# A change to a kernel

A Trainium2 kernel in raw Bass. Each change is traced through the code before it is run; then its result is given, and at the end why.

## The inputs

From the reference program:

~~~python
D_MODEL = 1024
BATCH = 1
SEQ = 512
DEPTH = 1
D_PLE = 256
RWKV_WIDTH = D_MODEL // 2
RWKV_HEAD = 64
RWKV_HEADS = RWKV_WIDTH // RWKV_HEAD
DECAY_LORA = 64
AAA_LORA = 64
GATE_LORA = 128
GN_EPS = RWKV_HEAD * 1e-5
DIFF_WIDTH = D_MODEL // 2
DIFF_HEADS = 4
DIFF_HEAD_DIM = DIFF_WIDTH // DIFF_HEADS // 2
SUBLN_EPS = 1e-5
Q_BLOCK = 128
D_FF = 4 * D_MODEL
NORM_EPS = 1e-6
RWKV_COLS = 3 * RWKV_WIDTH + DECAY_LORA + AAA_LORA + GATE_LORA
ATTN_COLS = 3 * DIFF_WIDTH
GATE_COLS = 2 * D_MODEL
IN_COLS = RWKV_COLS + ATTN_COLS + GATE_COLS
PLE_DIM = 256
EPS = 1e-6
GLA_HEADS = 4
GLA_DK = D_MODEL // 2 // GLA_HEADS
GLA_DV = D_MODEL // GLA_HEADS
GLA_RANK = 16
GLA_TAU = 16.0
GLA_CHUNK = 64
GLA_QK_W = GLA_HEADS * GLA_DK
GLA_V_W = GLA_HEADS * GLA_DV
ATT_GROUPS = ((128, 1), (512, 4), (2048, 16))
ATT_HEADS_PER_GROUP = 4
ATT_HEAD_DIM = 128
N_ATT_GROUPS = len(ATT_GROUPS)
N_ATT_HEADS = N_ATT_GROUPS * ATT_HEADS_PER_GROUP
ATT_W = ATT_HEADS_PER_GROUP * ATT_HEAD_DIM
def setup_inputs(seed=0):
    out = dict(first_inputs(seed))
    for name, value in second_inputs(seed + 1).items():
        if name != "x":
            out[name + "_2"] = value
    return out
def setup_inputs(seed=0):
    import zlib
    import numpy as np
    out = dict(_drawn_inputs(seed))
    spreads = {}
    factors = {'rwkv_w2': 8.0,
     'rwkv_a0': 3.804,
     'rwkv_a2': 4.272,
     'rwkv_k_k': 6.357,
     'rwkv_k_a': 3.326,
     'rwkv_lnx_w': 3.485,
     'rwkv_lnx_b': 8.0,
     'lam_k1': 2.745,
     'lam_k2': 4.305,
     'norm_ple_g': 7.851,
     'ln1_2': 4.016,
     'b_a_2': 3.345,
     'gla_gn_2': 22.068,
     'ln2_2': 12.078,
     'ln3_2': 200.0,
     'ln_f_2': 22.675,
     'p_2': 8.0,
     'w_pp_2': 8.0,
     'w_pg_2': 8.0,
     'rel_bias_2': 6.071}
    for name, (base, spread) in spreads.items():
        noise = np.random.default_rng([zlib.crc32(name.encode()), seed]).standard_normal(out[name].shape)
        drawn = base * np.exp(spread * noise) if base else spread * noise
        out[name] = jnp.asarray(drawn.astype(out[name].dtype))
    for name, factor in factors.items():
        out[name] = (out[name] * factor).astype(out[name].dtype)
    return out
~~~

## The kernel

This version passes the check below. Parts that the changes do not touch are left out, as marked.

~~~python
from contextlib import ExitStack
import numpy as np
import concourse.bass as bass
from concourse import mybir
F32 = mybir.dt.float32
F32R = mybir.dt.float32r
ALU = mybir.AluOpType
ACT = mybir.ActivationFunctionType
T = 512
NEG = -1.0e30
VECS = [("g_mix", 8), ("mu", 14), ("w0", 4), ("a0", 4), ("k_k", 4), ("k_a", 4), ("r_k", 4),
        ("lnx_w", 4), ("lnx_b", 4), ("subln", 1), ("g_mlp", 8), ("g_ple", 8), ("g_fin", 8),
# ... lines 13 to 52 left out
    def sig(self, *key):
        self.n += self.by
        if self.sem is None:
            assert key not in self.value, (self.name, key)
            self.value[key] = self.n
        assert self.value[key] == self.n, (self.name, key)
        return self.sem, self.by
    def at(self, *key):
        if any(isinstance(k, int) and k < 0 for k in key):
            return None
        if self.sem is None:
            return None
        return self.sem, self.value[key]
# ... lines 66 to 71 left out
        self.e, self.seen = e, {}
    def wait_ge(self, *marks):
        for m in marks:
            if m is not None and self.seen.get(id(m[0]), 0) < m[1]:
                self.seen[id(m[0])] = m[1]
                self.e.wait_ge(m[0], m[1])
# ... lines 78 to 91 left out
    for at in range(8 + skew):
# ... lines 93 to 109 left out
    at = {(0, 7): "evac", (1, 0): "sigmoid", (1, 1): "mult", (1, 2): "add", (1, 3): "square", (1, 4): "sum"}
# ... lines 111 to 124 left out
        for i, what in enumerate(("ga", "yg", "gb")):
# ... lines 126 to 131 left out
def due(base, j, k, at, lead=False):
# ... lines 133 to 181 left out
        for lev in range(1, 6):
# ... lines 183 to 191 left out
    at = [[] for _ in range(A_END + 1)]
# ... lines 193 to 202 left out
    for jj, rows in ((0, (174, 178, 181, 184)), (1, (196, 199, 202, 205))):
        put(f"f{jj}", *rows)
    seq = []
    for what, q, lev in core_steps():
# ... lines 207 to 225 left out
def build_kernel(nc, A):
    ctx = ExitStack()
    with ctx:
        def sb(name, cols, dt=F32, rows=128):
            return ctx.enter_context(nc.sbuf_tensor(name, [rows, cols], dt))
        def v3(a, n):
            return a.rearrange("p (a b) -> p a b", a=n)
        P = ctx.enter_context(nc.psum_tensor("P", [128, 8 * 512], F32))
        def bank(i):
            return P[:, 512 * i:512 * (i + 1)]
# ... lines 236 to 258 left out
        def cst(name):
            o, k = COFF[name]
            return CST[:, o:o + k]
# ... lines 262 to 275 left out
        FR, CO = (F0, F1), (C0, C1)
# ... lines 277 to 307 left out
        sizes = dict(kk=256, tmp=256, kp=256, ba=256, bon0=256, bon1=256, BK=512, BH=512, AR=512, G=1024, T=256, Q=256,
                     X=256, AX=512, W=256, VU=512, BT=512, QT=256)
# ... lines 310 to 319 left out
        rws = [slice(0, 64), slice(64, 128)]
        c64 = lambda v: v.rearrange("p j (c t) -> p j c t", c=2)
        jp4 = [(j, p) for j in range(2) for p in range(2)]
        jhp = [(j, p, h) for j in range(2) for h in range(2) for p in range(2)]
        class Pair:
            def __init__(self, jj):
                B_ = self.B = bufs[jj]
# ... lines 327 to 332 left out
                self.Gv = B_["G"].rearrange("p (h j c x t) -> p h j c x t", h=2, j=2, c=2, x=2)
                self.VU = B_["VU"].rearrange("p (j c n) -> p j c n", j=2, c=2)
                self.BT = B_["BT"].rearrange("p (j c n) -> p j c n", j=2, c=2)
                self.AX = v3(B_["AX"], 4)
                self.Tm, self.Qm, self.Xm, self.QT = B_["T"], B_["Q"], B_["X"], B_["QT"]
                self.Tm_h = self.Tm.rearrange("p (j h t) -> p j h t", j=2, h=2)
                self.Qm_h = self.Qm.rearrange("p (j h t) -> p j h t", j=2, h=2)
                self.TmD = self.Tm.rearrange("p (j c t) -> p j c t", j=2, c=2)
                self.XmD = self.Xm.rearrange("p (j c t) -> p j c t", j=2, c=2)
                self.QTD = self.QT.rearrange("p (j c t) -> p j c t", j=2, c=2)
                self.col = lambda n: vec(n)[:, js].unsqueeze(2).to_broadcast([128, 2, 128])
            def q(self, q):
                js, tk = self.js, slice(128 * q, 128 * q + 128)
                return Rf[:, js, tk], Kf[:, js, tk], Vf[:, js, tk], AAj[:, js, tk], \
# ... lines 347 to 355 stand in the diff
        KOF = [0, 512, 896, 1152]
        S = [AREN[:, 512 * 25 + 1280 * c:512 * 25 + 1280 * (c + 1)] for c in range(2)]
        PTD = AREN[:, 512 * 22:512 * 22 + 1280]
        BIAD, SQD, ROD = ar(30), ar(31), ar(32)
        QS, KS, KL = (arr(33), arr(34)), (arr(35), arr(36)), (arr(37), arr(40))
# ... lines 361 to 411 left out
        def tensor_program(e):
# ... lines 413 to 439 left out
            def dense():
# ... lines 441 to 455 left out
                for i, k in enumerate((4, 5, 6, 7, 0, 1, 2, 3)):
# ... lines 457 to 459 left out
                    if i == 7:
                        d.then_inc(*D.pe.sig("gate", 15))
# ... lines 462 to 561 left out
            def attention():
                for what, h, i, b in attn_steps():
                    VT = ar(20 + h % 2)
                    if what == "vt":
                        v = ar(14 + 3 * (h % 2) + 2)
                        w.wait_ge(dma("cst").at(0), D.dve.at("attn", 3 * h + 2), free.get(b))
                        for kb in range(4):
                            d = e.transpose(bank(b)[:, 128 * kb:128 * kb + 128], v[:, 128 * kb:128 * kb + 128], ident)
                        d.then_inc(*AT.pe.sig("vt", h))
# ... lines 571 to 595 left out
                    if what == "ss":
                        w.wait_ge(AT.act.at("sq", h), free.get(b))
                        e.matmul(bank(b), cst("ones"), SQD, start=True, stop=True).then_inc(*AT.pe.sig("ss", h))
# ... lines 599 to 615 left out
            def front(jj):
                F, p_ = FR[jj], pairs[jj]
                for q in range(4):
# ... lines 619 to 621 left out
                    e.matmul(bank(b)[:, 0:256], cst("bones"), p_.B["tmp"], start=True, stop=True).then_inc(
                        *F.pe.sig("ss", q))
                    free[b] = F.dve.at("max", q)
                    yield
                    yield
                    yield
            def core(jj, wide=False):
                C, F, p_ = CO[jj], FR[jj], pairs[jj]
                B_, AR, BK, BH, Gv, VU, BT, AX = p_.B, p_.AR, p_.BK, p_.BH, p_.Gv, p_.VU, p_.BT, p_.AX
# ... lines 631 to 637 stand in the diff
                def state(c, b):
                    sv = v3(ST[c % 4], 2)
                    o = take(b, C.dve.at("M", c // 2, 1), R.pool.at("s0", jj) if c == 0 else C.dve.at("st", c))
                    for j in range(2):
                        for h in range(2):
                            d = e.matmul(v3(o[:, 0:128], 2)[rws[h], j, :], kj(Tm, j, c % 2, h), sv[rws[h], j, :],
# ... lines 644 to 646 left out
                def mean(q, b):
                    o = take(b, C.act.at("y", q))
                    e.matmul(o[:, 0:256], cst("bones"), B_["W"], start=True, stop=True).then_inc(*C.pe.sig("mu", q))
                    free[b] = C.dve.at("yc", q)
                def variance(q, b):
                    o = take(b, C.act.at("ysq", q))
                    e.matmul(o[:, 0:256], cst("bones"), B_["ba"], start=True, stop=True).then_inc(*C.pe.sig("var", q))
                    free[b] = C.act.at("yln", q)
                def gate(q, b):
                    o = take(b, R.act.at("sg"), dma("g2").at(0))
                    for j in range(2):
                        d = e.matmul(v3(o[:, 0:256], 2)[:, j, :], G2[:, 128 * (2 * jj + j):128 * (2 * jj + j) + 128],
                                     GD[:, 128 * q:128 * q + 128], start=True, stop=True)
                    d.then_inc(*C.pe.sig("g2", q))
                    free[b] = C.dve.at("oa", q)
# ... lines 662 to 692 stand in the diff
                        o2 = v3(bank(b1)[:, 0:256], 2)
                        for j, p in jp4:
                            for h in range(2):
                                d = e.matmul(o2[rws[h], j, 64 * p:64 * p + 64], VU[:, j, p, 64 * h:64 * h + 64],
                                             Gu(slice(0, 128), j, p, h, 1), start=False, stop=(j, p) == (1, 1))
                        d.then_inc(*C.pe.sig("out", q))
                        free[b1] = C.act.at("y", q)
                for what, q, lev in core_steps():
                    _, _, Vq, _, _, _ = p_.q(q)
# ... lines 702 to 705 left out
                    if what == "G":
                        o = [take((b0, b1)[h], F.dve.at("b", q), F.dve.at("a", q), F.pool.at("r", q)) for h in range(2)]
                        for j, p in jp4:
                            for h in range(2):
                                d = e.matmul(v3(o[h], 4)[:, 2 * j + p, :], BK[rws[h], j, 2 * p:2 * p + 2, :],
                                             AR[rws[h], j, :, p, :], start=True, stop=True)
                                if (j, p) == (1, 1):
                                    d.then_inc(*C.pe.sig("g", q, h))
                        for h in range(2):
                            free[(b0, b1)[h]] = C.dve.at("gm", q, h)
                    if what == "T":
                        for h in range(2):
                            o = take((b0, b1)[h])
                            for j, p in jp4:
                                d = e.matmul(v3(o[:, 0:128], 2)[rws[p], j, :], AR[rws[h], j, 0, p, :],
                                             BK[rws[h], j, 3 * p, :], start=True, stop=True)
# ... lines 722 to 763 stand in the diff
                            xj = o[:, 0:256].rearrange("p (x j t) -> p x j t", x=2, j=2)
                            for j in range(2):
                                for h in range(2):
                                    e.matmul(xj[rws[h], 0, j, :], th(B_["W"], j, p, h),
                                             BT[rws[p], j, p, 64 * h:64 * h + 64], start=True, stop=True)
                            for j in range(2):
                                for h in range(2):
                                    d = e.matmul(xj[rws[h], 1, j, :], th(B_["W"], j, p, h), Gu(rws[p], j, p, h, 1),
                                                 start=True, stop=True)
                            d.then_inc(*C.pe.sig("m", q, p))
                            free[(b0, b1)[p]] = C.dve.at("QT", q, p)
                    if what == "N":
                        o = take(b0, C.act.at("U", q, 1))
# ... lines 777 to 814 left out
            def gla():
                ring = (2, 3, 6, 7)
                i = [0]
                def take(*marks):
                    b = ring[i[0] % 4]
                    i[0] += 1
                    w.wait_ge(*marks, free.get(b))
                    return b, bank(b)
                for h in range(4):
# ... lines 824 to 831 left out
                    for t in range(2):
# ... lines 833 to 837 left out
                        d.then_inc(*G.pe.sig("vt", h, t))
# ... lines 839 to 855 left out
                    for c in range(7):
                        tb, p = divmod(c, 2)
                        b, o = take(G.act.at("kt", h), G.act.at("vt", h, 1))
                        e.matmul(o[:, 0:256], gKTv[rws[p], tb, :], gVT[rws[p], tb, :], start=True, stop=True).then_inc(
# ... lines 860 to 877 left out
                    e.matmul(o, cst("ones"), gSQ[0], start=True, stop=True).then_inc(*G.pe.sig("ss", h))
                    free[b] = G.act.at("ln", h)
                    yield
            def dilated():
                i = [0]
                def take(*marks):
                    b = dil_bank(i[0])
                    i[0] += 1
                    w.wait_ge(*marks, free.get(b))
                    return b, bank(b)
                for n in range(12):
# ... lines 889 to 894 left out
                    d.then_inc(*L.pe.sig("vt", n))
# ... lines 896 to 964 left out
        def scalar_program(e):
            w = Port(e)
            def whi(n):
                w.wait_ge(raw(n), tile_done(n - NSPL))
                e.activation(WHI[n % NSPL][:, :], RAW[n % NRAW][:, :], ACT.Copy).then_inc(*D.act.sig("whi", n))
# ... lines 970 to 981 left out
            def norm_hi(N_):
# ... lines 983 to 986 left out
                e.activation(arr(tmps[0]), ar(acc), ACT.Copy).then_inc(*N.act.sig("hi", N_))
# ... lines 988 to 992 left out
            def hi(name, j, to, xs, *ready, **kw):
                w.wait_ge(*ready)
                e.activation(to[0], xs, ACT.Copy, **kw).then_inc(*D.act.sig(name, j))
            def begin():
                e.preload_act_table_set("natural_log_exp_and_others")
                w.wait_ge(dma("first").at(0))
                e.activation(WHI[0][:, 0:512], RAW[0][:, 0:512], ACT.Copy).then_inc(*D.act.sig("whi0"))
                for j in range(8):
# ... lines 1001 to 1003 left out
                    if j == 3:
                        w.wait_ge(raw(0))
                        e.activation(WHI[0][:, 512:1024], RAW[0][:, 512:1024], ACT.Copy).then_inc(*D.act.sig("whi", 0))
# ... lines 1007 to 1010 left out
            def dense():
                for j, k in lead2(12, 6):
# ... lines 1013 to 1015 left out
                    if (j, k) == (2, 1):
                        w.wait_ge(N.dve.at("n1", 8))
                        e.activation(arr(9), ar(38), ACT.Copy).then_inc(*N.act.sig("hi", "n1"))
# ... lines 1019 to 1092 left out
                for j, k in plain(16):
                    ahead(T_GL, j, k)
                    if (j, k) == (0, 4):
                        w.wait_ge(D.dve.at("ha", 0))
                        e.activation(HAP[0], HA[0:16, :], ACT.Copy).then_inc(*G.act.sig("ha"))
# ... lines 1098 to 1132 left out
                for j, k in last_rows():
# ... lines 1134 to 1139 left out
                    for i, at in gate_steps(j, k, 5):
# ... lines 1141 to 1144 left out
                        if at == "hi":
                            w.wait_ge(D.dve.at("x3b", i))
                            square("n8", i, ar(XB + i))
                            e.activation(ar(8 + i), ar(XB + i), ACT.Copy, scale=vec("ln_f", i)).then_inc(
# ... lines 1149 to 1156 left out
            def last_tile(t, half, at):
# ... lines 1158 to 1164 left out
                if at == "square":
# ... lines 1166 to 1168 left out
                    e.activation(ar(8 + t)[:, cs], xs, ACT.Copy, scale=vec("ln_f", t)).then_inc(
# ... lines 1170 to 1193 left out
            def embed_row(name, base, r, to):
# ... lines 1195 to 1197 left out
                if k == 1:
                    w.wait_ge(D.pe.at(name, i), dma(f"pw{i % 4}").at(i - 4) if name == "emb2" else None)
                    b = (4, 5, 6, 7, 0, 1, 2, 3)[i] if name == "emb2" else i % 4
                    e.activation(to(i), bank(b), ACT.Copy).then_inc(*D.act.sig(name, i))
# ... lines 1202 to 1205 left out
            def mlp(f, base, n2, h3, g_next, n3):
                H1 = f + "1"
                for q in range(4):
# ... lines 1209 to 1223 left out
                    for j, k in plain(8):
                        ahead(base + 16 * q + 8, j, k)
                        if q == 0 and k == 7:
                            w.wait_ge(D.pe.at(f + "2", 0, j))
                            e.activation(ar(22 + j), bank((0, 1, 2, 3)[j % 4]), ACT.Copy).then_inc(
# ... lines 1229 to 1235 left out
            def attention():
                for what, h, i, b in attn_steps():
                    if what == "vt":
                        q, k = ar(14 + 3 * (h % 2)), ar(14 + 3 * (h % 2) + 1)
                        w.wait_ge(AT.pe.at("vt", h))
                        e.activation(ar(20 + h % 2), bank(b), ACT.Copy).then_inc(*AT.act.sig("vt", h))
                        w.wait_ge(D.dve.at("attn", 3 * h + 1), AT.pe.at("qk", h - 1, 1, 3))
                        for c in range(2):
                            own, other = rws[c], rws[1 - c]
                            e.activation(QS[c][own], q[own], ACT.Copy).then_inc(*AT.act.sig("q", h, c))
                            e.activation(KS[c][own], k[own], ACT.Copy).then_inc(*AT.act.sig("k", h, c))
                            e.activation(KS[c][other], k[own], ACT.Copy).then_inc(*AT.act.sig("kx", h, c))
# ... lines 1248 to 1255 left out
                    if what == "pt":
                        n = 512 - 128 * i
                        w.wait_ge(AT.pe.at("pt", h, i), AT.pe.at("pv", h - 1))
                        e.activation(PTD[:, KOF[i]:KOF[i] + n], bank(b)[:, 0:n], ACT.Copy).then_inc(
                            *AT.act.sig("pt", h, i))
                    if what == "pv":
                        w.wait_ge(AT.pe.at("pv", h))
                        e.activation(ar(57 + h), bank(b), ACT.Copy).then_inc(*AT.act.sig("o", h))
# ... lines 1264 to 1291 left out
            def front(jj):
                F, p_ = FR[jj], pairs[jj]
                tmp = p_.B["tmp"]
                for q in range(4):
                    w.wait_ge(F.dve.at("kk", q), CO[jj].pe.at("bon", q - 1))
                    e.activation(tmp, p_.B["kk"], ACT.Square).then_inc(*F.act.sig("sq", q))
# ... lines 1298 to 1300 left out
                    w.wait_ge(F.act.at("ln", q))
                    e.activation(tmp, tmp, ACT.Exp, scale=-0.5).then_inc(*F.act.sig("rs", q))
                    yield
                    yield
                    yield
# ... lines 1306 to 1312 stand in the diff
                def root(q, o):
                    w.wait_ge(C.pe.at("var", q))
                    e.activation(B_["ba"], o[:, 0:256], ACT.Ln, scale=1.0 / 64, bias=EPSG).then_inc(*C.act.sig("yln", q))
                    w.wait_ge(C.act.at("yln", q))
                    e.activation(B_["ba"], B_["ba"], ACT.Exp, scale=-0.5).then_inc(*C.act.sig("yrs", q))
# ... lines 1318 to 1331 stand in the diff
                        yield
                        continue
# ... lines 1334 to 1350 stand in the diff
                        e.activation(p_.Xm, o0[:, 0:256], ACT.Copy).then_inc(*C.act.sig("N", q))
                    if what == "O":
                        w.wait_ge(C.pe.at("out", q))
                        e.activation(B_["W"], o1[:, 0:256], ACT.Copy).then_inc(*C.act.sig("y", q))
                    if what == "E" and lev == 0:
                        squares(3)
                    if what == "E" and lev == 1:
                        root(3, o1)
# ... lines 1359 to 1378 left out
            def biases():
                yield
                w.wait_ge(dma("rel").at(0), D.pe.at("emb", 7))
                e.activation(RBH[0:97], RB[0:97, 0:12], ACT.Copy).then_inc(*B.act.sig("rel", 0))
                e.activation(RBP[0:64], RB[0:64, 0:12], ACT.Copy).then_inc(*B.act.sig("rel", 1))
                w.wait_ge(dma("oneh").at(0), D.dve.at("HO", 7))
                for g, (wd, at, _) in enumerate(BIASES):
                    e.activation(OHP[g][0:97], OH[0:97, at:at + wd], ACT.Copy).then_inc(*B.act.sig("oneh", g))
# ... lines 1387 to 1396 left out
                e.activation(WA2P[0], WA2[0:16, :], ACT.Copy).then_inc(*B.act.sig("wa2"))
                yield
            def gla():
                i = [0]
                def take():
                    i[0] += 1
                    return bank((2, 3, 6, 7)[(i[0] - 1) % 4])
                ONE = cst("ones")[:, 0:1]
                for h in range(4):
# ... lines 1406 to 1419 left out
                    for t in range(2):
                        o = take()
                        w.wait_ge(G.pe.at("vt", h, t), G.pe.at("o", h - 1, 1))
                        e.activation(gVT[:, 2 * t:2 * t + 2, :], v3(o, 2), ACT.Copy).then_inc(*G.act.sig("vt", h, t))
# ... lines 1424 to 1426 left out
                    e.activation(gKT, o, ACT.Copy).then_inc(*G.act.sig("kt", h))
# ... lines 1428 to 1430 left out
                    for c in range(7):
                        o = take()
                        if c == 0:
                            w.wait_ge(G.pe.at("kv", h, 0), G.pe.at("o", h - 1, 1), dma("pw2").at(6))
                            e.activation(gST[:, 1, :], o[:, 0:256], ACT.Copy).then_inc(*G.act.sig("s", h))
# ... lines 1436 to 1446 left out
            def dilated():
                i = [0]
                def take():
                    i[0] += 1
                    return bank(dil_bank(i[0] - 1))
                for n in range(12):
# ... lines 1453 to 1456 left out
                    w.wait_ge(L.pe.at("vt", n), L.pe.at("pv", n - 1))
                    e.activation(dVT, o, ACT.Copy).then_inc(*L.act.sig("vt", n))
# ... lines 1459 to 1471 left out
                    for t in range(2 if g == 0 else 1):
# ... lines 1473 to 1475 left out
                        e.activation(dPT[:, 512 * t:512 * t + wd], o[:, 0:wd], ACT.Copy).then_inc(
# ... lines 1477 to 1480 left out
                    e.activation(perm(ar(n), g), inord(o, g), ACT.Copy).then_inc(*L.act.sig("og", n))
                    yield
                for g in range(3):
                    o = take()
                    w.wait_ge(L.pe.at("l", g), L.pe.at("qk", 11, 0))
                    e.activation(perm(dL[:, g, :], g), inord(o[0:4, :], g), ACT.Copy).then_inc(*L.act.sig("l", g))
# ... lines 1487 to 1493 left out
                for g in range(3):
                    e.activation(dLS[g][0], dL[:, g, :], ACT.Copy).then_inc(*L.act.sig("ls", g))
# ... lines 1496 to 1505 left out
            def ht_hi(h):
                w.wait_ge(L.pool.at("ht", h))
                e.activation(HT[h][0], ar(h), ACT.Copy).then_inc(*L.act.sig("HT", h))
# ... lines 1509 to 1511 left out
        def vector_program(e):
            w = Port(e)
            def mul(out, a, b):
                return e.tensor_tensor(out, a, b, ALU.mult)
            def add(out, a, b):
                return e.tensor_tensor(out, a, b, ALU.add)
# ... lines 1518 to 1566 left out
            def dense():
# ... lines 1568 to 1600 left out
                for j, k in list(plain(16))[3:]:
                    ahead(T_GA, j, k)
                    if k == 7:
                        if j < 15:
                            w.wait_ge(D.pe.at("gate", j), dma(f"g{j % 2}").at(j - 2), D.dve.at("rwkv", 13))
                            mul(usl[j % 2][:, 1:513], bank(j % 2), RS).then_inc(*D.dve.sig("gate", j))
                    if j == 15 and k > 3:
                        lo("HO", k, hblk(k), ar(53 + k), g=subg)
                    if (j, k) == (15, 7):
                        w.wait_ge(D.pe.at("gate", 15), dma("g1").at(13))
                        mul(usl[1][:, 1:513], bank(1), RS).then_inc(*D.dve.sig("gate", 15))
# ... lines 1612 to 1768 left out
            def result(half, i, n):
                cs = slice(256 * half, 256 * half + 256)
                y = v3(ar(8, 8), 8)[:, i:n, cs]
                w.wait_ge(N.act.at("rs", "n8", half), D.act.at("xg", n - 1, half) if n > 5 else D.act.at("xg", n - 1))
                mul(y, y, ar(6)[:, cs].unsqueeze(1).to_broadcast([128, n - i, 256])).then_inc(*D.dve.sig("y", half, n))
# ... lines 1774 to 1858 left out
            def attention():
                for what, h, i, b in attn_steps():
                    if what == "vt":
                        q, k = ar(14 + 3 * (h % 2)), ar(14 + 3 * (h % 2) + 1)
                        w.wait_ge(dma("cst").at(0), AT.dve.at("max", h - 1, 1, 3))
                        e.tensor_scalar(BIAD, cst("alibi"), 8.0 * 2.0 ** (-2.0 * (h + 1)), None, op0=ALU.mult).then_inc(
# ... lines 1865 to 1915 left out
            def front(jj):
                F, C, p_ = FR[jj], CO[jj], pairs[jj]
                v2, col, tmp = p_.v2, p_.col, p_.B["tmp"]
                for q in range(4):
                    Rq, Kq, _, Aq, epq, emq = p_.q(q)
                    w.wait_ge(cc(4 + 2 * jj), cc(5 + 2 * jj), F.dve.at("a", q - 1), R.act.at("em", 3), AT.dve.at("ob", 3))
                    mul(v2["kk"], Kq, col("k_k")).then_inc(*F.dve.sig("kk", q))
                    w.wait_ge(F.pool.at("rk", q - 1))
# ... lines 1924 to 1933 left out
                    w.wait_ge(C.pe.at("t", q - 1, 1), F.pool.at("bh", q - 1, 1), F.dve.at("kp", q))
                    mul(p_.BK[:, :, 1:3, :], c64(v2["kp"]), emq).then_inc(*F.dve.sig("k", q))
                    w.wait_ge(F.act.at("rs", q))
                    mul(p_.B["kk"], p_.B["kk"], tmp).then_inc(*F.dve.sig("kn", q))
                    w.wait_ge(F.dve.at("kn", q), F.dve.at("b", q - 1), C.dve.at("yn", q - 2))
                    e.scalar_tensor_tensor(out=v2["ba"], in0=v2["kk"], scalar=-1.0, in1=Aq, op0=ALU.mult,
# ... lines 1940 to 1942 left out
                    mul(p_.AR[:, :, 0, :, :], c64(v2["kk"]), epq[:, :, :, 0:64]).then_inc(*F.dve.sig("a", q))
                    w.wait_ge(F.dve.at("ba", q))
                    mul(p_.BK[:, :, 0:4:3, :], c64(v2["ba"]), emq).then_inc(*F.dve.sig("b", q))
                    yield
            def core(jj, wide=False):
                C, F, p_ = CO[jj], FR[jj], pairs[jj]
# ... lines 1949 to 1955 stand in the diff
                        *C.dve.sig("st", c + 1))
                def centred(q, o):
                    w.wait_ge(C.pe.at("mu", q))
                    e.scalar_tensor_tensor(out=B_["W"], in0=o[:, 0:256], scalar=-1.0 / 64, in1=B_["W"], op0=ALU.mult,
                                           op1=ALU.add).then_inc(*C.dve.sig("yc", q))
                def result(q, o):
                    y, bon = B_["W"], v2[f"bon{q % 2}"]
                    w.wait_ge(C.act.at("yrs", q), C.dve.at("yc", q))
                    mul(y, y, B_["ba"]).then_inc(*C.dve.sig("yn", q))
                    w.wait_ge(C.dve.at("yn", q), C.pool.at("bon", q))
                    for j in range(2):
                        e.scalar_tensor_tensor(out=v2["W"][:, j, :], in0=v2["W"][:, j, :],
                                               scalar=vec("lnx_w", js.start + j), in1=bon[:, j, :], op0=ALU.mult,
                                               op1=ALU.add).then_inc(*C.dve.sig("yb", q, j))
                    w.wait_ge(C.dve.at("yb", q, 1), C.pe.at("g2", q))
                    mul(p_.q(q)[0], v2["W"], v3(o[:, 0:256], 2)).then_inc(*C.dve.sig("oa", q))
                def second(what, q, lev):
# ... lines 1973 to 1984 stand in the diff
                    if wide:
                        second(what, q, lev)
                        yield
                        continue
                    if what == "G":
                        for h in range(2):
                            w.wait_ge(C.pe.at("g", q, h), C.pe.at("out", q - 1))
                            mul(v3(B_["G"], 8)[:, 4 * h:4 * h + 4, :], v3((o0, o1)[h], 4),
                                cst("maskg").unsqueeze(1).to_broadcast([128, 4, 128])).then_inc(*C.dve.sig("gm", q, h))
                    if what == "T":
                        for h in range(2):
                            w.wait_ge(C.pe.at("t", q, h), C.pe.at("s", 2 * q - 1))
                            mul(p_.Tm_h[:, :, h, :], v3((o0, o1)[h][:, 0:128], 2), lb(0, 2)).then_inc(
                                *C.dve.sig("t", q, h))
                        w.wait_ge(C.dve.at("t", q, 1))
# ... lines 2000 to 2012 stand in the diff
                            w.wait_ge(C.pe.at("m", q, p), C.pool.at("dg", q, p))
                            add(p_.TmD[:, :, p, :], p_.TmD[:, :, p, :], xj[:, 0]).then_inc(*C.dve.sig("M", q, p))
                            w.wait_ge(C.pe.at("out", q - 1))
                            add(p_.QTD[:, :, p, :], AR[:, :, 1, p, :], xj[:, 1]).then_inc(*C.dve.sig("QT", q, p))
                    if what == "S":
                        state(2 * q + 1, o0)
                    if what == "E" and lev == 0:
                        centred(3, o0)
                    if what == "E" and lev == 2:
                        result(3, o0)
# ... lines 2023 to 2039 left out
            def biases():
# ... lines 2041 to 2047 left out
                add(v3(BIAS[:, 1536:2048], 4), v3(BIAS[:, 1536:2048], 4),
                    cst("mblk").unsqueeze(1).to_broadcast([128, 4, 128])).then_inc(*B.dve.sig("bias"))
# ... lines 2050 to 2053 left out
            def gla():
                i = [0]
                def take():
                    i[0] += 1
                    return bank((2, 3, 6, 7)[(i[0] - 1) % 4])
                for h in range(4):
# ... lines 2060 to 2068 left out
                    e.tensor_tensor_scan(gS, cst("cmask"), gS, 0.0, op0=ALU.mult, op1=ALU.add).then_inc(
# ... lines 2070 to 2087 left out
                    for x, rw in enumerate(rws):
                        mul(gATv[rw, :, rw], v3(o, 4)[rw, :, rw],
                            cst("mgla")[rw].unsqueeze(1).to_broadcast([64, 4, 64])).then_inc(*G.dve.sig("at", h, x))
# ... lines 2091 to 2107 left out
            def dilated():
                i = [0]
                def take():
                    i[0] += 1
                    return bank(dil_bank(i[0] - 1))
# ... lines 2113 to 2155 left out
                e.tensor_tensor(dL, dL, dZ.unsqueeze(1).to_broadcast([4, 3, 512]), ALU.subtract).then_inc(
# ... lines 2157 to 2169 left out
                mul(dL, dL, dZ.unsqueeze(1).to_broadcast([4, 3, 512])).then_inc(*L.dve.sig("lw"))
# ... lines 2171 to 2194 left out
        def pool_program(e):
            w = Port(e)
            def mul(out, a, b):
                return e.tensor_tensor(out, a, b, ALU.mult)
            def add(out, a, b):
                return e.tensor_tensor(out, a, b, ALU.add)
# ... lines 2201 to 2204 left out
            def begin():
# ... lines 2206 to 2216 left out
                for c in range(2):
                    w.wait_ge(N.pool.at("add", "n1", 3))
                    e.memset(KL[c][rws[1 - c]].bitcast(F32), 0.0).then_inc(*AT.pool.sig("kz", c))
                w.wait_ge(dma("cst").at(0), AT.pool.at("kz", 1))
                e.tensor_copy(ONES[:, :], cst("ones")).then_inc(*K.pool.sig("one"))
# ... lines 2222 to 2224 left out
            def dense():
# ... lines 2226 to 2292 left out
                mul(y, y, ar(6)[:, 0:256].unsqueeze(1).to_broadcast([128, 2, 256])).then_inc(*D.pool.sig("y"))
# ... lines 2294 to 2323 left out
            def front(jj):
                F, C, p_ = FR[jj], CO[jj], pairs[jj]
                v2, col = p_.v2, p_.col
                for q in range(4):
# ... lines 2328 to 2330 left out
                    w.wait_ge(cc(2 * jj), cc(1 + 2 * jj), R.act.at("em", 3), AT.dve.at("ob", 3), C.pe.at("g", q - 1, 1),
                              C.dve.at("QT", q - 1, 1))
                    mul(p_.AR[:, :, 1, :, :], c64(Rq), epq[:, :, :, 1:65]).then_inc(*F.pool.sig("r", q))
                    w.wait_ge(F.dve.at("b", q), F.dve.at("k", q), C.pe.at("bt", q - 1))
                    for p in range(2):
                        mul(p_.BHf[:, :, 128 * p:128 * p + 128], p_.BKf[:, :, 128 * p:128 * p + 128],
                            epq[:, :, p, 64:65].to_broadcast([128, 2, 128])).then_inc(*F.pool.sig("bh", q, p))
                    mul(v2["tmp"], Rq, v2["kp"]).then_inc(*F.pool.sig("rkp", q))
                    w.wait_ge(F.pool.at("rkp", q))
                    mul(v2["tmp"], v2["tmp"], col("r_k")).then_inc(*F.pool.sig("rk", q))
                    yield
            def core(jj):
                C, F, p_ = CO[jj], FR[jj], pairs[jj]
                B_, v2, col = p_.B, p_.v2, p_.col
                for what, q, lev in core_steps():
                    _, _, _, _, epq, _ = p_.q(q)
# ... lines 2347 to 2354 stand in the diff
                        add(v3(p_.Qm, 4), v3(p_.Qm, 4), i64b).then_inc(*C.pool.sig("Q", q))
                    if what == "lb" and lev == 3:
                        bon = v2[f"bon{q % 2}"]
                        w.wait_ge(C.dve.at("bon", q))
                        add(bon, bon, col("lnx_b")).then_inc(*C.pool.sig("bon", q))
                    if what == "W":
                        w.wait_ge(C.pe.at("la", q, 5))
                        for p in range(2):
                            mul(p_.TmD[:, :, p, :], cst("i64").unsqueeze(1).to_broadcast([128, 2, 64]),
                                epq[:, :, p, 64:65].to_broadcast([128, 2, 64])).then_inc(*C.pool.sig("dg", q, p))
# ... lines 2365 to 2399 left out
        def sync_program(e):
# ... lines 2401 to 2515 left out
            def store_gate(j):
                w.wait_ge(D.dve.at("gate", j))
# ... lines 2518 to 2630 left out
        same = s // (2 * m) == j[None, :] // (2 * m)
        lv.append(same & (s % (2 * m) >= m) & (j[None, :] % (2 * m) < m))
    c["lvl"] = np.concatenate(lv, 1) * 1.0
    same = s // 2 == j[None, :] // 2
# ... lines 2635 to 2712 left out
~~~

## The check

Each version is built for the chip and then run in the instruction-level simulator with its race detector on. The run must end, and the outputs must be finite and agree with the reference within bounds. A version can fail by a data race, a semaphore race, a deadlock, NaN or inf, wrong values, a read of memory that it has not written, or a refusal by the build. The simulator fills memory that was never written with NaN and refuses most reads of bytes that still belong to an earlier tile.

## Change 1, to the kernel above

~~~diff
--- before.py
+++ after.py
@@ -347,9 +347,14 @@
                     EPj[:, js, 2 * q:2 * q + 2, :], c64(SWj[:, js, tk])
         pairs = [Pair(0), Pair(1)]
         th = lambda a, j, p, h: v3(a, 4)[rws[p], 2 * j + h, :]
+        tx = lambda a, j, p, h: v3(a, 4)[rws[p ^ h], 2 * j + h, :]
+        hj = lambda a: a.rearrange("p (j h t) -> p h j t", j=2, h=2)
         kj = lambda a, j, p, h: v3(a, 4)[rws[h], 2 * j + p, :]
         i64b = cst("i64").unsqueeze(1).to_broadcast([128, 4, 64])
         lb = lambda n, k: cst("lvl")[:, 64 * n:64 * n + 64].unsqueeze(1).to_broadcast([128, k, 64])
+        lb4 = lambda n: cst("lvl")[:, 64 * n:64 * n + 64].unsqueeze(1).unsqueeze(1).to_broadcast([128, 2, 2, 64])
+        def both(b, at, n):
+            return v3(P[:, 512 * b:512 * b + 1024], 2)[:, :, 0:2 * at].rearrange("p h (j t) -> p h j t", j=2)[:, :, :, at - n:at]
         def cc(j):
             return D.dve.at("rwkv", RCOLS.index(j))
         OFF = [0, 128, 384, 768]
@@ -631,7 +636,7 @@
                 Tm, Qm, Xm, QT = p_.Tm, p_.Qm, p_.Xm, p_.QT
                 Gu = lambda rows, j, p, h, x: Gv[rows, h, j, p, x, :]
                 ST = STs[jj]
-                b0, b1 = 2 + 2 * jj, 3 + 2 * jj
+                b0, b1, bw = 2 + 2 * jj, 3 + 2 * jj, 6 + jj
                 def take(b, *marks):
                     w.wait_ge(*marks, free.get(b))
                     return bank(b)
@@ -662,31 +667,31 @@
                 def second(what, q, lev):
                     if what == "la":
                         if lev == 1:
-                            o = take(b1, *[cc(8 + 2 * jj + j) for j in range(2)])
+                            o = take(bw, *[cc(8 + 2 * jj + j) for j in range(2)])
                             for j in range(2):
                                 e.transpose(v3(o, 4)[:, j, :], AR[:, j, 0, :, :], ident)
                             for j, p in jp4:
                                 d = e.matmul(v3(o, 4)[rws[1 - p], 2 + j, :], p_.q(q)[2][:, j, 64 * p:64 * p + 64], ident,
                                              start=True, stop=True)
                             d.then_inc(*C.pe.sig("av", q))
-                            free[b1] = C.act.at("vt", q, 1)
+                            free[bw] = C.act.at("vt", q, 1)
                         if lev == 2 and q:
-                            mean(q - 1, b1)
+                            mean(q - 1, bw)
                         if lev == 3:
-                            o = take(b1, F.pool.at("rk", q))
+                            o = take(bw, F.pool.at("rk", q))
                             e.matmul(o[:, 0:256], cst("bones"), B_["tmp"], start=True, stop=True).then_inc(
                                 *C.pe.sig("bon", q))
-                            free[b1] = C.dve.at("bon", q)
+                            free[bw] = C.dve.at("bon", q)
                         if lev == 4 and q:
-                            variance(q - 1, b1)
+                            variance(q - 1, bw)
                         if lev == 5 and q:
-                            gate(q - 1, b1)
+                            gate(q - 1, bw)
                     if what == "W":
-                        o = take(b1, F.pool.at("bh", q, 1))
+                        o = take(bw, F.pool.at("bh", q, 1))
                         for j, p in jp4:
                             d = e.transpose(v3(o, 4)[:, 2 * j + p, :], BH[:, j, 2 * p:2 * p + 2, :], ident)
                         d.then_inc(*C.pe.sig("bt", q))
-                        free[b1] = C.act.at("bt", q)
+                        free[bw] = C.act.at("bt", q)
                     if what == "N":
                         state(2 * q, b1)
                     if what == "O":
@@ -722,42 +727,49 @@
                             d.then_inc(*C.pe.sig("t", q, h))
                             free[(b0, b1)[h]] = C.dve.at("t", q, h)
                     if what == "la":
-                        o = take(b0, C.dve.at("T", q, lev - 1))
+                        o = [take(b, C.dve.at("T", q, lev - 1)) for b in (b0, b1)]
                         for j, p, h in jhp:
-                            d = e.matmul(th(o[:, 0:256], j, p, h), Gu(rws[p], j, p, h, 0), th(Tm, j, p, h),
+                            d = e.matmul(o[h][rws[p ^ h], 64 * j:64 * j + 64], Gu(rws[p], j, p, h, 0), th(Tm, j, p, h),
                                          start=True, stop=True)
                         d.then_inc(*C.pe.sig("la", q, lev))
-                        free[b0] = C.dve.at("X", q, lev)
+                        free[b0] = free[b1] = C.dve.at("X", q, lev)
                     if what == "lb":
                         q_mark = C.pool.at("Q", q) if lev == 1 else C.dve.at("Q", q, lev - 1)
+                        o = [take(b, C.dve.at("X", q, lev), q_mark) for b in (b0, b1)]
                         if lev < 5:
-                            o = take(b0, C.dve.at("X", q, lev), q_mark)
-                            for j, p, h in jhp:
-                                d = e.matmul(th(o[:, 0:256], j, p, h), th(Qm, j, p, h), th(Xm, j, p, h), start=True,
-                                             stop=True)
-                            d.then_inc(*C.pe.sig("lb", q, lev))
-                            free[b0] = C.dve.at("T", q, lev)
-                        b = b1 if lev < 5 else b0
-                        o = take(b, C.dve.at("X", q, lev), q_mark)
+                            for j in range(2):
+                                for h in range(2):
+                                    for p in range(2):
+                                        e.matmul(o[h][rws[p], 64 * j:64 * j + 64], tx(Qm, j, p, h), tx(Xm, j, p, h),
+                                                 start=True, stop=True)
+                                for h in range(2):
+                                    for p in range(2):
+                                        d = e.matmul(tx(o[0][:, 128:384], j, p, h), tx(Xm, j, p, h), tx(Qm, j, p, h),
+                                                     start=True, stop=True)
+                            d.then_inc(*C.pe.sig("lc", q, lev))
+                            free[b0], free[b1] = C.dve.at("Q", q, lev), C.dve.at("T", q, lev)
+                        else:
+                            take(bw, C.act.at("vt", q, 1), C.dve.at("gm", q, 1))
+                            for h in range(2):
+                                for j in range(2):
+                                    for p in range(2):
+                                        d = e.matmul(tx(o[0][:, 0:256], j, p, h), tx(Xm, j, p, h), tx(Qm, j, p, h),
+                                                     start=True, stop=True)
+                                    if (h, j) == (1, 1):
+                                        d.then_inc(*C.pe.sig("lc", q, 5))
+                                    for p in range(2):
+                                        d = e.matmul((o[1], bank(bw))[h][rws[p ^ h], 64 * j:64 * j + 64],
+                                                     Gu(rws[1 - p], j, p, h, 0), VU[rws[1 - p], j, p, 64 * h:64 * h + 64],
+                                                     start=True, stop=True)
+                            d.then_inc(*C.pe.sig("x1", q))
+                            free[b0], free[b1], free[bw] = C.dve.at("Q", q, 5), C.act.at("x1", q, 0), C.act.at("x1", q, 1)
+                    if what == "W":
+                        o = [take(b, C.dve.at("Q", q, 5), C.act.at("x1", q, 1)) for b in (b0, b1)]
                         for j, p, h in jhp:
-                            d = e.matmul(th(o[:, 0:256], j, p, h), th(Xm, j, p, h), th(Qm, j, p, h), start=True,
-                                         stop=True)
-                        d.then_inc(*C.pe.sig("lc", q, lev))
-                        free[b] = C.dve.at("Q", q, lev)
-                        if lev == 5:
-                            o = take(b1, C.act.at("vt", q, 1), C.dve.at("gm", q, 1))
-                            for j, p, h in jhp:
-                                d = e.matmul(th(o[:, 0:256], j, p, h), Gu(rws[1 - p], j, p, h, 0),
-                                             VU[rws[1 - p], j, p, 64 * h:64 * h + 64], start=True, stop=True)
-                            d.then_inc(*C.pe.sig("x1", q))
-                            free[b1] = C.act.at("x1", q)
-                    if what == "W":
-                        o = take(b0, C.dve.at("Q", q, 5), C.act.at("x1", q))
-                        for j, p, h in jhp:
-                            d = e.matmul(v3(o, 4)[rws[p], 2 * j + h, :], th(Qm, j, p, h), AX[rws[p], 2 * j + h, :],
+                            d = e.matmul(o[h][rws[p], 128 * j:128 * j + 128], tx(Qm, j, p, h), AX[rws[p ^ h], 2 * j + h, :],
                                          start=True, stop=True)
                         d.then_inc(*C.pe.sig("w", q))
-                        free[b0] = C.act.at("U", q, 1)
+                        free[b0] = free[b1] = C.act.at("U", q, 1)
                     if what == "M":
                         for p in range(2):
                             o = take((b0, b1)[p], C.act.at("W", q), C.act.at("bt", q))
@@ -1306,7 +1318,8 @@
             def core(jj, wide=False):
                 C, F, p_ = CO[jj], FR[jj], pairs[jj]
                 B_, VU, AX = p_.B, p_.VU, p_.AX
-                o0, o1 = bank(2 + 2 * jj), bank(3 + 2 * jj)
+                b0, o1, ow = 2 + 2 * jj, bank(3 + 2 * jj), bank(6 + jj)
+                o0 = bank(b0)
                 def squares(q):
                     w.wait_ge(C.dve.at("yc", q), F.dve.at("b", min(q + 1, 3)))
                     e.activation(B_["ba"], B_["W"], ACT.Square).then_inc(*C.act.sig("ysq", q))
@@ -1318,14 +1331,18 @@
                 def second(what, q, lev):
                     if what == "la" and lev == 1:
                         w.wait_ge(C.pe.at("av", q), C.pe.at("w", q - 1))
-                        e.activation(AX[:, :, 0:64], v3(o1[:, 0:256], 4), ACT.Copy).then_inc(*C.act.sig("ax", q))
+                        o4 = v3(ow[:, 0:256], 4)
+                        e.activation(AX[:, 0:4:2, 0:64], o4[:, 0:4:2, :], ACT.Copy).then_inc(*C.act.sig("ax", q, 0))
+                        for p in range(2):
+                            e.activation(AX[rws[1 - p], 1:4:2, 0:64], o4[rws[p], 1:4:2, :], ACT.Copy).then_inc(
+                                *C.act.sig("ax", q, 1 + p))
                         w.wait_ge(C.pe.at("out", q - 1))
                         for p in range(2):
-                            e.activation(VU[rws[1 - p], :, p, :], v3(o1, 4)[rws[1 - p], 2:4, :], ACT.Copy).then_inc(
+                            e.activation(VU[rws[1 - p], :, p, :], v3(ow, 4)[rws[1 - p], 2:4, :], ACT.Copy).then_inc(
                                 *C.act.sig("vt", q, p))
                     if what == "W":
                         w.wait_ge(C.pe.at("bt", q), C.pe.at("n", q - 1), R.pe.at("a", 3))
-                        e.activation(B_["BT"], o1, ACT.Copy).then_inc(*C.act.sig("bt", q))
+                        e.activation(B_["BT"], ow, ACT.Copy).then_inc(*C.act.sig("bt", q))
                 for what, q, lev in core_steps():
                     if wide:
                         second(what, q, lev)
@@ -1334,17 +1351,17 @@
                     if what == "lb" and lev == 2 and q:
                         squares(q - 1)
                     if what == "lb" and lev == 4 and q:
-                        root(q - 1, o1)
+                        root(q - 1, ow)
                     if what == "lb" and lev == 5:
                         w.wait_ge(C.pe.at("x1", q), C.pe.at("w", q - 1))
-                        e.activation(AX[:, :, 64:128], v3(o1[:, 0:256], 4), ACT.Copy).then_inc(*C.act.sig("x1", q))
+                        for h, o in enumerate((o1, ow)):
+                            e.activation(AX[:, h:4:2, 64:128], v3(o[:, 0:128], 2), ACT.Copy).then_inc(*C.act.sig("x1", q, h))
                     if what == "W":
-                        o4 = v3(o0, 4)
                         w.wait_ge(C.pe.at("w", q), C.dve.at("oa", q - 1))
-                        e.activation(v3(B_["W"], 4), o4[:, :, 0:64], ACT.Copy).then_inc(*C.act.sig("W", q))
+                        e.activation(hj(B_["W"]), both(b0, 128, 128)[:, :, :, 0:64], ACT.Copy).then_inc(*C.act.sig("W", q))
                         for p in range(2):
-                            e.activation(VU[rws[p], :, p, :].rearrange("p j (h t) -> p j h t", h=2),
-                                         o4[rws[p], :, 64:128].rearrange("p (j h) t -> p j h t", j=2), ACT.Copy).then_inc(
+                            e.activation(VU[rws[p], :, p, :].rearrange("p j (h t) -> p h j t", h=2),
+                                         both(b0, 128, 64)[rws[p]], ACT.Copy).then_inc(
                                 *C.act.sig("U", q, p))
                     if what == "N":
                         w.wait_ge(C.pe.at("n", q), C.pe.at("lc", q, 5))
@@ -1949,7 +1966,8 @@
                 B_, v2, AR, js = p_.B, p_.v2, p_.AR, p_.js
                 Tm, Qm, Xm = p_.Tm, p_.Qm, p_.Xm
                 ST = STs[jj]
-                o0, o1 = bank(2 + 2 * jj), bank(3 + 2 * jj)
+                b0, o1, ow = 2 + 2 * jj, bank(3 + 2 * jj), bank(6 + jj)
+                o0 = bank(b0)
                 def state(c, o):
                     w.wait_ge(C.pe.at("s", c), C.act.at("N", c // 2))
                     add(v3(ST[(c + 1) % 4], 2), v3(o[:, 0:128], 2), p_.XmD[:, :, c % 2, :]).then_inc(
@@ -1973,12 +1991,12 @@
                     Vq = p_.q(q)[2]
                     if what == "la":
                         if lev == 2 and q:
-                            centred(q - 1, o1)
+                            centred(q - 1, ow)
                         if lev == 3:
                             w.wait_ge(C.pe.at("bon", q), *[cc(8 + 2 * jj + j) for j in range(2)], C.dve.at("yb", q - 2, 1))
-                            mul(v2[f"bon{q % 2}"], v3(o1[:, 0:256], 2), Vq).then_inc(*C.dve.sig("bon", q))
+                            mul(v2[f"bon{q % 2}"], v3(ow[:, 0:256], 2), Vq).then_inc(*C.dve.sig("bon", q))
                         if lev == 5 and q:
-                            result(q - 1, o1)
+                            result(q - 1, ow)
                     if what == "N":
                         state(2 * q, o1)
                 for what, q, lev in core_steps():
@@ -2000,13 +2018,12 @@
                         add(v3(Tm, 4), v3(Tm, 4), i64b).then_inc(*C.dve.sig("T", q, 0))
                     if what == "la":
                         w.wait_ge(C.pe.at("la", q, lev), C.dve.at("st", 2 * q) if lev == 1 and q else None)
-                        mul(v3(Xm, 4), v3(o0[:, 0:256], 4), lb(lev, 4)).then_inc(*C.dve.sig("X", q, lev))
+                        mul(hj(Xm), both(b0, 64, 64), lb4(lev)).then_inc(*C.dve.sig("X", q, lev))
                     if what == "lb":
+                        w.wait_ge(C.pe.at("lc", q, lev), C.pool.at("Q", q))
                         if lev < 5:
-                            w.wait_ge(C.pe.at("lb", q, lev))
-                            add(Tm, Tm, o0[:, 0:256]).then_inc(*C.dve.sig("T", q, lev))
-                        w.wait_ge(C.pe.at("lc", q, lev), C.pool.at("Q", q))
-                        add(Qm, Qm, (o1 if lev < 5 else o0)[:, 0:256]).then_inc(*C.dve.sig("Q", q, lev))
+                            add(hj(Tm), hj(Tm), both(b0, 64, 64)).then_inc(*C.dve.sig("T", q, lev))
+                        add(Qm, Qm, o0[:, 128:384] if lev < 5 else o0[:, 0:256]).then_inc(*C.dve.sig("Q", q, lev))
                     if what == "M":
                         for p in range(2):
                             xj = (o0, o1)[p][:, 0:256].rearrange("p (x j t) -> p x j t", x=2, j=2)
@@ -2347,8 +2364,8 @@
                     if what == "T":
                         for p in range(2):
                             for h in range(2):
-                                w.wait_ge(C.dve.at("gm", q, h), C.pe.at("w", q - 1), C.pool.at("q0", q, 0, 1) if p else None)
-                                mul(p_.Qm_h[rws[p], :, h, :], p_.Gv[rws[p], h, :, p, 0, :],
+                                w.wait_ge(C.dve.at("gm", q, h), C.pe.at("w", q - 1), C.pool.at("q0", q, p, 0) if h else C.pool.at("q0", q, 0, 1) if p else None)
+                                mul(p_.Qm_h[rws[p ^ h], :, h, :], p_.Gv[rws[p], h, :, p, 0, :],
                                     cst("m1t")[rws[p]].unsqueeze(1).to_broadcast([64, 2, 64])).then_inc(
                                     *C.pool.sig("q0", q, p, h))
                         w.wait_ge(C.pool.at("q0", q, 1, 1))
~~~

### Trace

1. Hunks in order.
- Helpers: `tx` (rows `p^h`, block 2j+h), `hj`, `lb4` and `both` (two adjacent banks as p,h,j,t).
- Tensor: new bank `bw = 6 + jj`. `second` moves av, mean, bon, variance, gate and bt from b1 to bw.
- Tensor la/lb/W: outputs are split by h over b0 and b1, key "lb" is dropped, and x1 uses b1 and bw.
- Scalar: AX is filled in three copies ("ax",q,0..2), "x1" becomes (q,0) and (q,1), and the W/U copies read both banks.
- Vector: X and T adds use `both`; Q is read at o0 128:384 or 0:256.
- Pool: q0 writes Qm rows `p^h`, with more self waits.

2. Views. With jj=0, `both(2,64,64)` takes P columns 1024:2048 as [128,2,512], keeps 0:128, splits j=2 and t=64, and slices 0:64. That gives [128,2,2,64]. `both(2,128,128)[..., 0:64]` is the first half of each 128-column j block, and `both(2,128,64)` is columns 64:128. `hj(Xm)` has shape h,j,t too. `lb4` is [128,2,2,64]. All have three free dims, and each Vector instruction has only one PSUM tensor input.

3. Is Qm layout consistent? Pool reads `Gv[rws[p], h, :, p, 0, :]` and writes `Qm_h[rws[p ^ h], :, h, :]`: p=0,h=1 lands in rows 64:128. That is tx. The identity add covers 128 rows and the 64-wide identity was already used for both halves, so the swap does not alter it. Both inputs start at rws[p]; only the output shifts. Rules on a shifted Pool output: the Trainium skill does not say; Scalar already does such a shift in `KS[c][other], k[own]`, which says nothing certain about Pool. This leaves a little risk.

4. Are the Pool writes ordered? Order (0,0),(0,1),(1,0),(1,1). (0,1) waits for q0(0,0), (1,0) for q0(0,1), (1,1) for q0(1,0), and the add for q0(1,1). The chain is complete, so increments cannot swap across Q7 cores. Overwriting Qm waits for `C.pe.at("w", q - 1)`, the last reader.

5. la. Contraction rows p of Gu and of `th(Tm)`, output `o[h][rws[p ^ h], ...]`. X is therefore tx when copied rowwise. Bank b0 (h=0): output half x comes from row tile x. Bank b1 (h=1): half x comes from row tile 1-x. Do different row tiles ever meet in one bank and quadrant, which the Trainium skill's PSUM page says raises a collision?
- lb, T part: `o[h][rws[p]]` from rows p^h. b0 straight, b1 crossed: same as la.
- lc: `tx(o[0][:, 128:384])` from tx operands, straight in b0 for both h.
- lev 5: lc straight in b0. x1 with h=0 goes to b1 rows p from rows 1-p, crossed; h=1 goes to bw rows 1-p from rows 1-p, straight.
- W: b0 straight, b1 `rws[p]` from p^1, crossed.
Each bank half sees one row tile within a step. T and G before la use other tiles, but la waits for `C.dve.at("T", q, 0)`, after Vector has consumed them.

6. Values in lb. `tx(Qm)` times `tx(Xm)` both start at rows p^h, and the product goes to rows p, block (h,j), added to `hj(Tm)`: Tm stays th, as la reads it. X^T Q goes to tx rows and is added to Qm at columns 128:384. The T outputs use 0:128 of each bank, so no columns overlap. Every matmul has start=True and stop=True and nothing accumulates, so cleared bits do not matter.

7. Release marks, q=0, lev 1: take b0,b1 after T(0,0); X frees both. lb waits for X and pool Q. Then `free[b0], free[b1] = Q, T`. Vector waits for lc(q,1), the last matmul of the step, then adds T, then Q. b0 is read by both adds and is released by the later one; b1 only by T. la lev 2 waits T(0,1) and through `free[b0]` Q(0,1). Middle trip lev 3: same, with bon in bw untouched by lc. Last, lev 5: b0 freed by Q(q,5), b1 by x1(q,0), bw by x1(q,1). Vector rewrites Xm only after the next la completes, behind lc in matmul order. Tm's T add follows completed la reads.

8. Signal order in lev 5: loop h,j,p emits "lc",5 at (1,1) after its two lc matmuls, then the last two x1 matmuls, with "x1" on the final one. All eight lc matmuls precede the lc signal. Vector reads b0 while PE writes bw: different banks.

9. bw use: av (freed by vt(q,1), after all three ax copies on Scalar), mean (yc), bon (bon), variance (yln), gate (oa), x1 (x1(q,1)), bt (bt). Each consumer was moved: `ow` in ax, vt, bt, root, centred, bon, result and the h=1 copy of x1. At E, `root(3, o1)`, `centred(3, o0)` and `result(3, o0)` keep their banks, and no printed hunk changes those PE calls.

10. Could the early `take(bw, ...)` before lc5 deadlock? lc5 now waits for oa(q-1). oa is issued in `second` at la lev 5, Q(q,5) at lb lev 5. Oa needs g2, issued by PE at la 5, and yrs from Scalar's lb 4. None depends on lc5. The wide streams' exact interleave is left out, yet earlier lc(3) on b1 already needed bon(q) from the same `second`, one step before its Q. That places the wide stream soon enough, unless its lag changes.

11. AX. av output has rows p, block 2j+h. h=0 blocks 0,2 are copied straight; h=1 blocks 1,3 go `AX[rws[1 - p], 1:4:2, 0:64]` from `o4[rws[p]]`. x1: h=0 from o1, rows p; h=1 from ow, rows 1-p. Both match `AX[rws[p ^ h], 2j+h]` in W. W waits for x1(q,1), after x1(q,0) and every ax. Overwriting waits for w(q-1).

12. W output rows p, block h: Scalar copies it to `hj(B_["W"])`, th again, as M reads. U goes to `VU[rws[p], :, p, :]` viewed h,j,t, with a matching source. M takes banks after `U(q,1)`, the last read of both.

13. Other users of banks 6 and 7: gla's ring waits `free.get(b)`. `front` sets `free[b]` on a bank whose choice is left out; whether its wait has `free.get` is not printed. Other readers of the dropped key "lb", of ("ax",q) or ("x1",q) would sit in left-out lines; all printed ones were renamed. The dg write of Tm waits la(q,5), still the last Tm read there.

14. Weighing: no fault was found in layout, banks or marks. Remaining risks are the unprinted sharing of banks 6/7 with front, and the Pool output shift. The riskiest new access is Vector's read of both banks for T against the following la writes, closed by `free[b0], free[b1] = C.dve.at("Q", q, lev), C.dve.at("T", q, lev)`. The forecast is a pass.

Verdict before the run: it passes the check (chance of passing: 82 in 100).

### Result

The version passed the check.

## Why change 1 passed

A near version failed with a data race:

~~~text
RaceCondition: Serialization hazard (Pool instruction with Q7 core 4 writing SBUF partitions 64-79 then Pool instruction with Q7 core 0 writing SBUF partitions 64-79): the earlier instruction is Pool instruction #35 and engine Pool is only synchronized with Pool instructions through #34 when the current instruction issues; two Q7 cores both reading, or both writing, the same 16 SBUF partitions at the same time can corrupt data and hang the Pool engine (seen on trn2 hardware). Make the Pool engine wait for the earlier instruction's completion before it issues the current one.
Earlier instruction:
[cut]
~~~

From that version to this one:

~~~diff
--- before.py
+++ after.py
@@ -2365,5 +2365,5 @@
                         for p in range(2):
                             for h in range(2):
-                                w.wait_ge(C.dve.at("gm", q, h), C.pe.at("w", q - 1), C.pool.at("q0", q, 0, 1) if p else None)
+                                w.wait_ge(C.dve.at("gm", q, h), C.pe.at("w", q - 1), C.pool.at("q0", q, p, 0) if h else C.pool.at("q0", q, 0, 1) if p else None)
                                 mul(p_.Qm_h[rws[p ^ h], :, h, :], p_.Gv[rws[p], h, :, p, 0, :],
                                     cst("m1t")[rws[p]].unsqueeze(1).to_broadcast([64, 2, 64])).then_inc(
~~~

The sharpest risk is Pool's write to the far half: `mul(p_.Qm_h[rws[p ^ h], :, h, :]` sends (p,h)=(0,1) to partitions 64 to 127. Q7 cores are counted from the operand's start partition, so core 0 writes 64-79 here, while in a 128-row Pool instruction core 4 does.

The near version waited on Pool only `if p`, so (0,1) was issued with no Pool wait. Its message names core 4 and then core 0, both writing 64-79, with Pool synchronized only through #34 while #35 was outstanding. The later instruction is likely q0(q,0,1). The earlier one is likely a full-width Pool write just before q0; its text is cut.

The passing line adds `C.pool.at("q0", q, p, 0) if h`. Waiting for q0(q,0,0) also covers older Pool work, since each core takes its instructions in order and completion needs all eight. The rule comes from the message; the GPSIMD skill page adds that consecutive Pool instructions are no barrier between cores.

In the kernel before the change, (0,1) wrote `rws[0]`, and the first start at 64 was p=1, already behind `C.pool.at("q0", q, 0, 1) if p else None`.

In the PSUM part, straight and crossed row tiles go to separate banks wherever they would otherwise meet, and `free` marks hold each bank for its last reader.

The trace in hindsight. The forecast was right. Step 4 decided the Pool risk: it ran all four q0 waits and found the chain complete. Its reason was thin: it spoke of increments swapping and never asked which core serves partitions 64-79, nor about the full-width instruction before q0(q,0,0). Step 3 left the shifted output as a doubt; the pass settles it for the build and the simulator only. Step 10 rested on the left-out interleave and step 13 on the left-out bank choice in `front`; the pass closes both for this build. Running the `mul` on a chip: not run.

To carry over. When a Pool instruction's output moves to a different start partition, recount which Q7 core serves each 16 partitions, and check that a wait covers the preceding Pool instructions that reached those partitions through another core.
